# A change to a kernel

A Trainium2 kernel in Tile. Each change is traced through the code before it is run; then its result is given, and at the end why.

## The inputs

From the reference program:

~~~python
D_MODEL = 1024
BATCH = 1
SEQ = 1024
DEPTH = 1
DEC_BATCH = 8
DEC_SEQ = 1
PAST_LEN = 8192
PAGE_SIZE = 128
BRANCH_W = D_MODEL // 2
N_BRANCH = 3
CONV_W = 3
CONV_GROUPS = 8
CHUNK = 128
SGU_HEADS = 8
SGU_HEAD_DIM = BRANCH_W // SGU_HEADS
POOL_WINDOWS = (2, 4, 8, 16)
POOL_GROUPS = len(POOL_WINDOWS)
POOL_GROUP_DIM = BRANCH_W // POOL_GROUPS
POOL_BUF = max(POOL_WINDOWS) - 1
EPS = 1e-6
IN_SIZES = (BRANCH_W, BRANCH_W, BRANCH_W, BRANCH_W,
            BRANCH_W, BRANCH_W, BRANCH_W,
            BRANCH_W, BRANCH_W,
            D_MODEL, D_MODEL, D_MODEL)
IN_COLS = sum(IN_SIZES)
IN_SPLITS = [int(s) for s in np.cumsum(IN_SIZES)[:-1]]
kernel_name = 'hybrid_conv_sgu_pool_decoder_step'
_first_inputs = setup_inputs
_narrow_inputs = setup_inputs
~~~

The reference program's inputs, by name, type and shape:

~~~text
x_prompt: float32 [1, 1024, 1024]
x_sample: float32 [8, 1, 1024]
c_prompt: float32 [1, 1024]
c_sample: float32 [8, 1024]
state_conv: float32 [1, 8, 2, 512]
state_pool: float32 [1, 8, 15, 512]
w_ada: float32 [1, 1024, 3072]
b_ada: float32 [1, 3072]
norm_g: float32 [1, 1024]
w_in: float32 [1, 1024, 7680]
conv_w: float32 [1, 3, 512]
conv_b: float32 [1, 512]
lnv_g: float32 [1, 512]
lnv_b: float32 [1, 512]
sgu_w: float32 [1, 8, 128, 128]
sgu_b: float32 [1, 8, 128]
pool_w: float32 [1, 4, 128, 128]
pool_b: float32 [1, 512]
pool_scale: float32 [1, 512]
w_branch: float32 [1, 3, 512, 1024]
w_out: float32 [1, 1024, 1024]
final_g: float32 [1024]
~~~

## The kernel

This version passes the check below.

~~~python
from contextlib import ExitStack
import numpy as np
import concourse.bass as bass
import concourse.tile as tile
from concourse import mybir
from concourse._compat import with_exitstack
from concourse.masks import make_identity
F32 = mybir.dt.float32
F32R = mybir.dt.float32r
AF = mybir.ActivationFunctionType
ALU = mybir.AluOpType
AX = mybir.AxisListType
P = 128
D = 1024
W = 512
SEQ = 1024
NS = 8
T = SEQ + NS
CN = 344
NC = T // CN
KD = D // P
KW = W // P
NH = 8
EPS = 1e-6
SLOT = 1040
NSLOT = 47
NG1 = 6
EARLY = 2
HP, HS = SEQ // 2, NS // 2
H = HP + HS
HC = H // 2
GC = ((0, HP, 4), (HP, HP, 4), (SEQ, NS, 1))
NB = 6
BS = H // NB
ORDER = (0, 4, 1, 5, 2, 6, 3, 7)
OUTER = (4, 5, 6, 7, 2, 3)
REST = (0, 1)
OC = ((128, 388, 4), (644, 388, 4), (0, 256, 2))
OE = 128
WIN = (2, 4, 8, 16)
def f32(ap):
    return ap.bitcast(F32)
@with_exitstack
def hybrid_step_kernel(ctx: ExitStack, tc: tile.TileContext, ins, outs):
    nc = tc.nc
    ctx.enter_context(tc.manual_schedule())
    cp = ctx.enter_context(tc.tile_pool(name="const", bufs=1))
    sp = ctx.enter_context(tc.tile_pool(name="slots", bufs=NSLOT))
    sm = ctx.enter_context(tc.tile_pool(name="small", bufs=2))
    pp = ctx.enter_context(tc.tile_pool(name="psum", bufs=8, space=bass.MemoryType.PSUM))
    dp = ctx.enter_context(tc.tile_pool(name="spill", bufs=1, space=bass.MemoryType.DRAM))
    def S(name, cols=SLOT, dt=F32, rows=P):
        return sp.tile([rows, cols], dt, tag="T", name=name)
    def S3(name, a, b, dt=F32):
        return sp.tile([P, a, b], dt, tag="T", name=name)
    def DR(name):
        return dp.tile([P, T], F32, tag=name, name=name)
    def halves(ap):
        return ap.rearrange("p (h t) -> p h t", h=2)
    def samples(ap):
        return halves(ap)[:, :, HP:H]
    def by_half(ap):
        return ap.rearrange("p (h t) -> p h t", h=2)
    def PS(name):
        return pp.tile([P, 512], F32, tag="ps", name=name)
    V, A_, G_, PE, Q = nc.vector, nc.scalar, nc.gpsimd, nc.tensor, nc.sync
    def split(src, hi, lo):
        A_.activation(hi, src, AF.Copy)
        V.tensor_tensor(lo, src, f32(hi), ALU.subtract)
    def newton(r, v, q):
        V.tensor_tensor(q, r, r, ALU.mult)
        V.scalar_tensor_tensor(q, q, -0.5, v, ALU.mult, ALU.mult)
        V.scalar_tensor_tensor(r, q, 1.5, r, ALU.add, ALU.mult)
    def chunk(c):
        return slice(c * CN, (c + 1) * CN)
    pk = cp.tile([P, 8 * 9 + 24 + 16], F32, name="pk")
    Q.dma_start(pk, ins["pk"])
    cT = pk[:, 0:72].rearrange("p (k j) -> p k j", k=KD)
    b_ada = pk[:, 72:96]
    norm_g = pk[:, 96:104]
    final_g = pk[:, 104:112]
    ones = cp.tile([P, P], F32, name="ones")
    V.memset(ones, 1.0)
    eps = cp.tile([P, 1], F32, name="eps")
    G_.memset(eps, EPS)
    ident = cp.tile([P, P], F32, name="ident")
    make_identity(nc, ident)
    sel = cp.tile([P, NS], F32, name="sel")
    V.tensor_reduce(sel, ident.rearrange("p (g j) -> p j g", g=4)[:, 0:NS, :], axis=AX.X, op=ALU.add)
    invc = cp.tile([P, 16], F32, name="invc")
    for t in range(16):
        G_.memset(invc[:, t : t + 1], 1.0 / (t + 1))
    sc = cp.tile([P, KD, 32], F32, name="sc")
    V.memset(sc, 0.0)
    warm = cp.tile([P, 1], F32, name="warm")
    A_.activation(warm, ones[:, 0:1], AF.Silu)
    A_.activation(sc[:, :, 0:9], cT, AF.Silu)
    A_.activation(warm, ones[:, 0:1], AF.Sqrt)
    b1 = cp.tile([P, KD], F32, name="b1")
    V.tensor_scalar_add(b1, b_ada[:, 8:16], 1.0)
    Ac = cp.tile([P, KD, 9], F32, name="Ac")
    Sc = cp.tile([P, KD, 9], F32, name="Sc")
    gt = cp.tile([P, KD, 9], F32, name="gt")
    hs = cp.tile([P, KD, 32], F32, name="hs")
    G_.memset(hs, 0.0)
    hhi = [S(f"hhi{k}", T, F32R) for k in range(KD)]
    hlo = [S(f"hlo{k}", T, F32R) for k in range(KD)]
    xh = {}
    xsm = cp.tile([P, KD, NS], F32, name="xsm")
    def cols_of(hf):
        return slice(H * hf, H * hf + H)
    def load_x(k):
        xh[k] = S(f"x{k}", T)
        for hf in range(2):
            Q.dma_start(xh[k][:, H * hf : H * hf + HP], ins[f"xT{hf}"][:, k, :])
        G_.tensor_copy(samples(xh[k]), xsm[:, k, :].rearrange("p (h t) -> p h t", h=2))
    def load_ada(k):
        t = [S3(f"ada{k}_{h}", 4, 256) for h in range(2)]
        for h in range(2):
            Q.dma_start(t[h], ins["ada"][k, :, 4 * h : 4 * h + 4, :])
        return t
    bv = {}
    NV = SEQ // P
    def load_wbv(i):
        k = ORDER[i]
        if i % 2 == 0:
            bv["pair"] = S3(f"bvr{i}", 2, W)
        bv["raw", k] = bv["pair"][:, i % 2, :]
        Q.dma_start(bv["raw", k], ins["wbv"][:, k, :])
    def split_wbv(i):
        k = ORDER[i]
        w = bv["w", k] = S3(f"bvw{k}", 2, W, F32R)
        A_.activation(w[:, 0, :], bv["raw", k], AF.Copy)
        return lambda: V.tensor_tensor(w[:, 1, :], bv["raw", k], f32(w[:, 0, :]), ALU.subtract)
    def row_sums(ps, sq, n, nb, start, stop):
        bs = n // nb
        for b in range(nb):
            PE.matmul(ps[:bs, b : b + 1], lhsT=sq[:, b * bs : (b + 1) * bs], rhs=ones[:, 0:1], start=start and b == 0,
                      stop=stop, skip_group_check=True)
    def sum_squares():
        ps = [PS(f"ss{hf}") for hf in range(2)]
        sq = {}
        for i, k in enumerate(ORDER):
            sq[i] = S(f"sq{k}", T)
            if i < KD - 1:
                A_.activation(sq[i], xh[k], AF.Square)
                if 0 < i < KD - 2:
                    V.tensor_tensor(sq[i], sq[i], sq.pop(i - 1), ALU.add)
                warm_up(6)
        for hf in (1, 0):
            A_.activation(sq[i][:, cols_of(hf)], xh[k][:, cols_of(hf)], AF.Square)
        for hf in (1, 0):
            c = cols_of(hf)
            V.tensor_tensor(sq[i - 1][:, c], sq[i - 1][:, c], sq[i - 2][:, c], ALU.add)
            V.tensor_tensor(sq[i][:, c], sq[i][:, c], sq[i - 1][:, c], ALU.add)
            row_sums(ps[hf], sq[i][:, c], H, NB, True, True)
        return ps
    def rsqrt_mean(name, ps, n, nb):
        bs = n // nb
        v, r, q = (sm.tile([P, 8], F32, tag=f"rm{i}", name=f"rm{i}{name}")[:bs, :nb] for i in range(3))
        V.tensor_scalar(v, ps[:bs, :nb], 1.0 / D, EPS, ALU.mult, ALU.add)
        A_.activation(r, ps[:bs, :nb], AF.Sqrt, scale=1.0 / D, bias=eps[:bs])
        V.reciprocal(r, r)
        newton(r, v, q)
        dg = S(f"dg{name}", n)
        V.tensor_tensor(dg[:bs].rearrange("p (b t) -> p b t", b=nb),
                        ident[:bs, :bs].rearrange("p (o t) -> p o t", o=1).to_broadcast([bs, nb, bs]),
                        r.rearrange("p (b o) -> p b o", o=1).to_broadcast([bs, nb, bs]), ALU.mult)
        return dg
    def spread(name, dg, n, nb):
        bs = n // nb
        ps = PS(f"sp{name}")
        PE.matmul(ps[:, :n], lhsT=ones[:bs, :], rhs=dg[:bs, :n], start=True, stop=True)
        return ps[:, :n]
    rs_ = {"B": S("rB", T)}
    def rstd_all(hf, dg):
        return [spread(f"x{hf}{s}", dg[:, s * HC : (s + 1) * HC], HC, NB // 2) for s in range(2)]
    def rstd_keep(hf, ps):
        for s in range(2):
            A_.activation(rs_["B"][:, H * hf + HC * s : H * hf + HC * s + HC], ps[s], AF.Copy)
    def h_norm_first(k, hf, ps):
        for s in range(2):
            c = slice(H * hf + HC * s, H * hf + HC * s + HC)
            V.tensor_tensor(xh[k][:, c], xh[k][:, c], ps[s], ALU.mult)
    def h_norm(k, c):
        V.tensor_tensor(xh[k][:, c], xh[k][:, c], rs_["B"][:, c], ALU.mult)
    def h_mod(k, h0, h1):
        x = halves(xh[k])[:, h0:h1, :]
        a, b, s = x[:, :, 0:HP], x[:, :, HP:H], slice(1 + HS * h0, 1 + HS * h1)
        sam = lambda t: t.rearrange("p (h t) -> p h t", t=HS)
        A_.activation(a, a, AF.Identity, scale=Ac[:, k, 0:1], bias=Sc[:, k, 0:1])
        G_.tensor_tensor(b, b, sam(Ac[:, k, s]), ALU.mult)
        G_.tensor_tensor(b, b, sam(Sc[:, k, s]), ALU.add)
        G_.tensor_copy(sam(hs[:, k, HS * h0 : HS * h1]), b)
        A_.activation(halves(hhi[k])[:, h0:h1, :], x, AF.Copy)
    def h_lo(k, h0, h1):
        c = slice(H * h0, H * h1)
        V.tensor_tensor(hlo[k][:, c], xh[k][:, c], f32(hhi[k][:, c]), ALU.subtract)
    def ada_mm(k, t):
        ps = PS(f"pada{k}")
        for r in range(2):
            for g in range(4):
                kk = 4 * r + g
                PE.matmul(ps[32 * g : 32 * g + 32, :256], lhsT=sc[:, kk, :], rhs=t[r][:, g, :],
                          start=r == 0, stop=r == 1)
        sb = sm.tile([P, 256], F32, tag="adap", name=f"adap{k}")
        A_.activation(sb, ps[:, :256], AF.Copy)
        return sb, ps[:, 256:512]
    def ada_tr(k, sb, ps):
        for h in range(2):
            PE.transpose(ps[:, h * P : (h + 1) * P], sb[:, h * P : (h + 1) * P], ident)
        s = sm.tile([P, 2, 9], F32, tag="adas", name=f"adas{k}")
        V.tensor_reduce(s, ps.rearrange("p (h g j) -> p h j g", h=2, g=4)[:, :, 0:9, :],
                        axis=AX.X, op=ALU.add)
        V.tensor_scalar(Sc[:, k, :], s[:, 0, :], b_ada[:, k : k + 1], None, ALU.add)
        V.tensor_scalar(Ac[:, k, :], s[:, 1, :], b1[:, k : k + 1], norm_g[:, k : k + 1], ALU.add, ALU.mult)
    def warm_up(n):
        ps = PS("warm") if n else None
        for i in range(n):
            PE.matmul(ps[:, :P], lhsT=ones, rhs=ones, start=True, stop=True)
    tt = {}
    def t_steps(k):
        a, b = xh[k], xh[k + 4]
        def first():
            if k % 2 == 0:
                tt["f", k // 2] = S3(f"t1f{k}", 2, H)
            G_.tensor_tensor(tt["f", k // 2][:, k % 2, :], a[:, H:], a[:, :H], ALU.subtract)
            G_.tensor_tensor(b[:, H:], b[:, H:], a[:, H:], ALU.subtract)
        def hi(n, t):
            tt[n, k] = S3(f"t{n}_{k}", 2, H, F32R)
            A_.activation(tt[n, k][:, 0, :], t, AF.Copy)
        def lo(n, t):
            V.tensor_tensor(tt[n, k][:, 1, :], t, f32(tt[n, k][:, 0, :]), ALU.subtract)
        t3, t2, t4 = b[:, H:], a[:, :H], b[:, :H]
        def second():
            V.tensor_tensor(t2, t3, a[:, :H], ALU.add)
            hi(3, t3)
            hi(2, t2)
        def third():
            V.tensor_tensor(t4, t4, t2, ALU.subtract)
            hi(4, t4)
        def fourth():
            lo(4, t4)
            del xh[k], xh[k + 4]
        return [first, second, lambda: lo(3, t3), third, lambda: lo(2, t2), fourth]
    def t1_split():
        for k in range(KW):
            split(tt["f", k // 2][:, k % 2, :], hhi[k][:, H:], hlo[k][:, H:])
        del tt["f", 0], tt["f", 1]
    vacc = {}
    def v_mm(i, k, start, stop):
        c0 = i * P + HS * (i >= NV // 2)
        w, lh, ll = bv["w", k], hhi[k][:, c0 : c0 + P], hlo[k][:, c0 : c0 + P]
        PE.matmul(vacc[i], lhsT=lh, rhs=w[:, 0, :], start=start, stop=False)
        PE.matmul(vacc[i], lhsT=lh, rhs=w[:, 1, :], start=False, stop=False)
        PE.matmul(vacc[i], lhsT=ll, rhs=w[:, 0, :], start=False, stop=stop)
    warm_up(13)
    Q.dma_start(xsm, ins["xT2"])
    for k in ORDER:
        load_x(k)
    ada = {}
    for i in range(3):
        load_wbv(i)
        ada[i] = load_ada(ORDER[i])
    every = slice(0, T)
    ss = sum_squares()
    dg = {1: rsqrt_mean("x1", ss[1], H, NB)}
    w_lo = {0: split_wbv(0)}
    dg[0] = rsqrt_mean("x0", ss[0], H, NB)
    sb = {0: ada_mm(ORDER[0], ada.pop(0))}
    w_lo.pop(0)()
    sp_ = {1: rstd_all(1, dg[1])}
    h_norm_first(ORDER[0], 1, sp_[1])
    ada_tr(ORDER[0], *sb.pop(0))
    sp_[0] = rstd_all(0, dg[0])
    h_mod(ORDER[0], 1, 2)
    h_norm_first(ORDER[0], 0, sp_[0])
    rstd_keep(1, sp_.pop(1))
    h_mod(ORDER[0], 0, 1)
    rstd_keep(0, sp_.pop(0))
    h_lo(ORDER[0], 1, 2)
    h_lo(ORDER[0], 0, 1)
    h_norm(ORDER[1], every)
    sb[1] = ada_mm(ORDER[1], ada.pop(1))
    w_lo[1] = split_wbv(1)
    for i in OUTER:
        vacc[i] = PS(f"v{i}")
    t_todo = []
    def t_next(n):
        for f in t_todo[:n]:
            f()
        del t_todo[:n]
    for i in range(KD):
        k = ORDER[i]
        if i + 2 < KD:
            ada[i + 2] = load_ada(ORDER[i + 2])
            load_wbv(i + 2)
        if i % 2:
            t_todo += t_steps(ORDER[i - 1])
        if i == 0:
            for j in OUTER[:3]:
                v_mm(j, k, True, False)
        if i + 1 < KD:
            n = ORDER[i + 1]
            ada_tr(n, *sb.pop(i + 1))
            h_mod(n, 0, 2)
            w_lo.pop(i + 1)()
        if i:
            for j in OUTER[:3]:
                v_mm(j, k, False, i == KD - 1)
        if i + 2 < KD:
            sb[i + 2] = ada_mm(ORDER[i + 2], ada.pop(i + 2))
            w_lo[i + 2] = split_wbv(i + 2)
            h_norm(ORDER[i + 2], every)
        t_next(1 if i + 2 < KD else 2)
        if i + 1 < KD:
            h_lo(n, 0, 2)
        for j in OUTER[3:]:
            v_mm(j, k, i == 0, i == KD - 1)
        t_next(1)
    del rs_["B"], bv["pair"]
    dg = ss = None
    t_next(2)
    jobs = []
    behind = []
    class Job:
        def __init__(self, dma=None, split=None, mm=None, post=None, dur=0.0, ahead=(34.0, 23.0)):
            self.dma, self.split, self.mm, self.post = dma, split, mm, post
            self.dur, self.ahead = dur, ahead
            jobs.append(self)
    def later(cost, f):
        behind.append((cost, f))
    def do_behind(room=None):
        while behind and (room is None or room > 0):
            cost, f = behind.pop(0)
            f()
            if room is not None:
                room -= cost
    def wjob(name, src, parts, kk, rhs, post, share=None, idx=0, ahead=(34.0, 23.0)):
        st = share if share is not None else {}
        def dma():
            if "raw" in st:
                return
            st["raw"] = S(f"{name}r", parts * kk * P)
            Q.dma_start(st["raw"], src)
        def spl():
            if "hi" in st:
                return
            st["hi"] = S(f"{name}h", parts * kk * P, F32R)
            st["lo"] = S(f"{name}l", parts * kk * P, F32R)
            split(st["raw"], st["hi"], st["lo"])
        def mm():
            rhi, rlo = rhs()
            ps = [PS(f"{name}{idx}p{c}") for c in range(NC)]
            for k in range(kk):
                f = slice((idx * kk + k) * P, (idx * kk + k + 1) * P)
                for c in range(NC):
                    PE.matmul(ps[c][:, :CN], lhsT=st["hi"][:, f], rhs=rhi[k][:, chunk(c)], start=k == 0, stop=False)
                for c in range(NC):
                    PE.matmul(ps[c][:, :CN], lhsT=st["hi"][:, f], rhs=rlo[k][:, chunk(c)], start=False, stop=False)
                for c in range(NC):
                    PE.matmul(ps[c][:, :CN], lhsT=st["lo"][:, f], rhs=rhi[k][:, chunk(c)], start=False,
                              stop=k == kk - 1)
            st["ps", idx] = [p[:, :CN] for p in ps]
        Job(dma, spl, mm, lambda: post(st["ps", idx]), dur=kk * NC * 3 * 0.157, ahead=ahead)
    y_d = {(br, j): DR(f"yd{br}_{j}") for br in range(3) for j in range(KW)}
    sig_d = {(br, m): DR(f"sd{br}_{m}") for br in range(3) for m in range(KD)}
    def finish_y(y, br, j):
        Q.dma_start(y_d[br, j], y)
    def b_block(n, k, cols):
        if n in ("B11", "T1"):
            c = slice(cols.start + H * (n == "T1"), cols.stop + H * (n == "T1"))
            return hhi[k][:, c], hlo[k][:, c]
        if n in ("B21", "B22"):
            c = slice(cols.start + H * (n == "B22"), cols.stop + H * (n == "B22"))
            return hhi[k + KW][:, c], hlo[k + KW][:, c]
        return tt[n, k][:, 0, cols], tt[n, k][:, 1, cols]
    def pair_jobs(name, n1, n2, post, o1=None, after=None, early_b21=False):
        st = {}
        cs = [slice(i * HC, (i + 1) * HC) for i in range(2)]
        def dma():
            for x, n in (("a", n1), ("b", n2)):
                st[x] = S(f"{name}{x}", KD * P)
                if n >= 0:
                    Q.dma_start(st[x], ins["win"][n])
                else:
                    Q.dma_start(st[x].rearrange("p (k f) -> p k f", k=KD),
                                ins["w1"][:, :, (-n - 1) * P : -n * P].rearrange("k p f -> p k f"))
        def spl(blk, src):
            def f():
                a, b = st["a"], st["b"]
                if blk == "T1":
                    s = st["s"] = S3(f"{name}s", 2, W)
                    V.tensor_tensor(s[:, 0, :], b[:, :W], b[:, W:], ALU.add)
                    V.tensor_tensor(s[:, 1, :], s[:, 0, :], a[:, :W], ALU.subtract)
                if blk == 3:
                    V.tensor_tensor(b[:, :W], a[:, :W], b[:, :W], ALU.subtract)
                if blk == "B22":
                    V.tensor_tensor(a[:, W:], a[:, W:], st["s"][:, 1, :], ALU.subtract)
                w = st["w", blk] = S3(f"{name}w{blk}", 2, W, F32R)
                split(src(), w[:, 0, :], w[:, 1, :])
            return f
        def mm(bank, blk, start, stop):
            def f():
                w = st["w", blk]
                for s in range(2):
                    if start:
                        st[bank, s] = PS(f"{name}{bank}{s}")
                    o = st[bank, s][:, :HC]
                    for k in range(KW):
                        bh, bl = b_block(blk, k, cs[s])
                        f_ = slice(k * P, (k + 1) * P)
                        PE.matmul(o, lhsT=w[:, 0, f_], rhs=bh, start=start and k == 0, stop=False,
                                  skip_group_check=True)
                        PE.matmul(o, lhsT=w[:, 0, f_], rhs=bl, start=False, stop=False, skip_group_check=True)
                        PE.matmul(o, lhsT=w[:, 1, f_], rhs=bh, start=False, stop=stop and k == KW - 1,
                                  skip_group_check=True)
                del st["w", blk]
            return f
        def snap(bank, to):
            def f():
                st[to] = S(f"{name}{to}", H)
                for s in range(2):
                    A_.activation(st[to][:, cs[s]], st[bank, s][:, :HC], AF.Copy)
            return f
        def first(half, bank, other):
            def f():
                if "O1" not in st and o1 is None:
                    st["O1"] = S(f"{name}o1", T)
                for s in range(2):
                    ps, x = st[bank, s][:, :HC], st[other][:, cs[s]]
                    if o1 is None:
                        V.tensor_tensor(st["O1"][:, half * H + s * HC : half * H + (s + 1) * HC], ps, x, ALU.add)
                    else:
                        o1(half, s, ps, x)
                    del st[bank, s]
                del st[other]
            return f
        def second():
            st["O2"] = S(f"{name}o2", T)
            for s in range(2):
                V.tensor_tensor(st["O2"][:, H + s * HC : H + (s + 1) * HC], st["B1", s][:, :HC], st["p5"][:, cs[s]],
                                ALU.add)
            del st["p5"]
        def last():
            post(st.pop("O1", None), st.pop("O2"), [st.pop(("B1", s))[:, :HC] for s in range(2)])
            st.clear()
        a = lambda h: (lambda: st["a"][:, h * W : (h + 1) * W])
        b = lambda h: (lambda: st["b"][:, h * W : (h + 1) * W])
        sm_ = lambda h: (lambda: st["s"][:, h, :])
        steps = [
            (a(0), "B1", "B11", True, False, snap("B1", "p1")),
            (sm_(0), "B5", "T1", True, False, snap("B5", "p5")),
            (sm_(1), "B1", 2, False, False, snap("B1", "u2")),
            (a(1), "B2", "B21", True, True, first(0, "B2", "p1")),
            (b(0), "B1", 3, False, False, second),
            (a(1), "B5", "B22", False, True, first(1, "B5", "u2")),
            (b(1), "B1", 4, False, True, last),
        ]
        if early_b21:
            steps.insert(1, steps.pop(3))
        for i, (src, bank, blk, start, stop, do) in enumerate(steps):
            Job(dma if i == 0 else None, spl(blk, src), mm(bank, blk, start, stop), do, dur=2.85,
                ahead=(24.0, 12.0 if early_b21 and i == 0 else 6.0))
            if after and i in after:
                after[i]()
    vstat = cp.tile([P, NV + 1, 2], F32, name="vstat")
    def bv_dma2():
        bv["g"] = S3("lnv", 2, W)
        Q.dma_start(bv["g"][:, 0, :], ins["lnv_g"].partition_broadcast(P))
        Q.dma_start(bv["g"][:, 1, :], ins["lnv_b"].partition_broadcast(P))
        bv["ws"] = S3("ws", NH, P)
        Q.dma_start(bv["ws"], ins["wsT"])
        G_.affine_select(out=bv["ws"], in_=bv["ws"], pattern=[[0, NH], [1, P]], compare_op=ALU.is_ge,
                         fill=0.0, base=0, channel_multiplier=-1)
        bv["bias2"] = S3("sgub", 8, P)
        bv["bias"] = bv["bias2"][:, 0:4, :]
        bv["col"] = cp.tile([P, 2, KW], F32, name="lnvc")
        for i, x in enumerate(("lnv_g", "lnv_b")):
            Q.dma_start(bv["col"][:, i, :], ins[x].rearrange("(g p) -> p g", p=P))
        bv["w00"] = cp.tile([P, 4], F32, name="w00")
        for e in range(2):
            rows = slice(64 * e, 64 * e + 64)
            Q.dma_start(bv["bias"][rows], ins["sgu_b"].rearrange("(g e) t -> e g t", e=2)[e].partition_broadcast(64))
            Q.dma_start(bv["w00"][rows], ins["w00"][e].partition_broadcast(64))
    stat = []
    def v_keep(i):
        if ("v", i // 2) not in bv:
            bv["v", i // 2] = S3(f"v{i // 2}", 2, W)
        A_.activation(bv["v", i // 2][:, i % 2, :], vacc.pop(i), AF.Gelu_apprx_tanh)
        if i in REST:
            for j in range(NV):
                if ("v", j // 2) in bv and j not in stat:
                    stat.append(j)
                    later(1.3, lambda j=j: v_stat(j, bv["v", j // 2][:, j % 2, :], P))
    def rest_job():
        def mm():
            for i in REST:
                vacc[i] = PS(f"v{i}")
            for k in ORDER:
                for i in REST:
                    v_mm(i, k, k == ORDER[0], k == ORDER[-1])
                del bv["w", k]
        def post():
            for i in REST:
                v_keep(i)
            later(0.6, v_scale)
            for j in range(NV):
                later(1.3, lambda j=j: v_norm_t(j))
        Job(small_dma, None, mm, post, dur=11.2)
    def v_scale():
        rs = bv["rs"] = v_rsqrt(0, NV, P)
        nm = bv["nm"] = sm.tile([P, NV], F32, tag="nm", name="nm")
        V.scalar_tensor_tensor(nm, vstat[:, 0:NV, 0], -1.0, rs, ALU.mult, ALU.mult)
    def after_h():
        for i in OUTER:
            v_keep(i)
        t_next(len(t_todo))
        t1_split()
        bvs_mm()
    def v_stat(i, v, n):
        b6 = sm.tile([P, 6], F32, tag="bn", name=f"bn{i}")
        V.bn_stats(b6[:n], v)
        V.bn_aggr(vstat[:n, i, :], b6[:n])
    def v_rsqrt(i0, m, n):
        va, rs, q = (sm.tile([P, NV], F32, tag=f"vn{j}", name=f"vn{j}_{i0}")[:n, :m] for j in range(3))
        V.tensor_scalar(va, vstat[:n, i0 : i0 + m, 1], EPS, None, ALU.add)
        A_.activation(rs, va, AF.Sqrt)
        V.reciprocal(rs, rs)
        newton(rs, va, q)
        return rs
    def v_norm(i, v, rs, n):
        V.tensor_scalar(v, v, vstat[:n, i, 0:1], rs, ALU.subtract, ALU.mult)
        V.tensor_tensor(v, v, bv["g"][:n, 0, :], ALU.mult)
        V.tensor_tensor(v, v, bv["g"][:n, 1, :], ALU.add)
    def v_norm_t(i):
        v, j = bv["v", i // 2][:, i % 2, :], slice(i, i + 1)
        A_.activation(v, v, AF.Identity, scale=bv["rs"][:, j], bias=bv["nm"][:, j])
        if i == NV - 1:
            vp = S("v_p", W)
            later(0.7, lambda: V.tensor_tensor(vp, v, bv["g"][:, 0, :], ALU.mult))
            def keep():
                V.tensor_tensor(vp, vp, bv["g"][:, 1, :], ALU.add)
                Q.dma_start(outs["v_p"], vp)
            later(0.7, keep)
    def mix_bias():
        ps = PS("rows")
        for g in range(KW):
            for e in range(2):
                PE.matmul(ps[64 * e : 64 * e + 64, g * P : (g + 1) * P], lhsT=ones[:, 0:64], rhs=bv["ws"][:, 2 * g + e, :],
                          start=True, stop=True)
        b = bv["mb"] = bv["bias2"][:, 4:8, :]
        for g in range(KW):
            V.scalar_tensor_tensor(b[:, g, :], ps[:, g * P : (g + 1) * P], bv["col"][:, 1, g : g + 1], bv["bias"][:, g, :],
                                   ALU.mult, ALU.add)
    def bvs_mm():
        ps = PS("bvs")
        for r in range(2):
            for g in range(4):
                kk = 4 * r + g
                PE.matmul(ps[32 * g : 32 * g + 32, :], lhsT=hs[:, kk, :], rhs=bv["raw", kk],
                          start=r == 0, stop=r == 1)
        bv["vv"] = S3("vsamples", 2, W)
        A_.activation(bv["vv"][:, 0, :], ps, AF.Copy)
        for k in range(KD):
            del bv["raw", k]
    def bvs_sum():
        bv["ps"] = PS("bvs2")
        PE.matmul(bv["ps"][:NS], lhsT=sel, rhs=bv["vv"][:, 0, :], start=True, stop=True)
    def bvs_post():
        bv["vs"] = bv["vv"][:NS, 1, :]
        A_.activation(bv["vs"], bv["ps"][:NS], AF.Gelu_apprx_tanh)
        v_stat(NV, bv["vs"], NS)
        v_norm(NV, bv["vs"], v_rsqrt(NV, 1, NS), NS)
        Q.dma_start(outs["v_s"], bv["vs"])
    mix, done = {}, {}
    def sgu_job(g):
        st = {}
        def mm():
            for hf in range(2):
                ps = st[hf] = PS(f"mix{g}_{hf}")
                for c in range(4):
                    ch = 4 * hf + c
                    for e in range(2):
                        v = bv["v", ch // 2][:, ch % 2, g * P + 64 * e : g * P + 64 * e + 64]
                        PE.matmul(ps[64 * e : 64 * e + 64, c * P : (c + 1) * P], lhsT=v,
                                  rhs=bv["ws"][:, 2 * g + e, :], start=True, stop=True)
            st["s"] = PS(f"vsT{g}")
            PE.transpose(st["s"][:, :NS], bv["vs"][:, g * P : (g + 1) * P], ident[:NS, :NS])
        def post():
            m = mix[g] = S(f"mix{g}", T)
            for hf in range(2):
                V.scalar_tensor_tensor(m[:, H * hf : H * hf + HP].rearrange("p (c t) -> p c t", c=4),
                                       st[hf].rearrange("p (c t) -> p c t", c=4), bv["col"][:, 0, g : g + 1],
                                       bv["mb"][:, g : g + 1, :].to_broadcast([P, 4, P]), ALU.mult, ALU.add)
            V.tensor_scalar(samples(m), by_half(st["s"][:, :NS]), bv["w00"][:, g : g + 1], bv["bias"][:, g, 0:1],
                            ALU.mult, ALU.add)
            if g == KW - 1:
                later(0.5, small_copy)
                for x in [x for x in bv if x not in ("col", "w00")]:
                    del bv[x]
        Job(None, None, mm, post, dur=1.9)
    def b_pair(name, n, i, func):
        def post(o0, o1, ps):
            for c in range(2):
                A_.activation(o1[:, c * HC : (c + 1) * HC], ps[c], func)
            A_.activation(o1[:, H:], o1[:, H:], func)
            A_.activation(o0, o0, func)
            for j, o in enumerate((o0, o1)):
                later(1.3, lambda o=o, g=2 * i + j: y_b(g, o))
        return f"{name}{i}", n[0], n[1], post
    def y_b(g, o):
        V.tensor_tensor(mix[g], mix[g], o, ALU.mult)
        done[g] = done.get(g, 0) + 1
        if done[g] == 2:
            finish_y(mix.pop(g), 1, g)
    pk2 = cp.tile([P, 24], F32, name="pk2")
    stc = cp.tile([P, 4, NS, 2], F32, name="stc")
    stp = cp.tile([P, 4, NS, 15], F32, name="stp")
    cnew_p = cp.tile([P, 4, 2], F32, name="cnew_p")
    cnew_s = cp.tile([P, 4, NS, 2], F32, name="cnew_s")
    pnew_p = cp.tile([P, 4, 15], F32, name="pnew_p")
    pnew_s = cp.tile([P, 4, NS, 15], F32, name="pnew_s")
    conv_w = lambda j, t: pk2[:, 3 * j + t : 3 * j + t + 1]
    conv_b = pk2[:, 12:16]
    pool_b = pk2[:, 16:20]
    pool_s = pk2[:, 20:24]
    def small_dma():
        Q.dma_start(pk2, ins["pk2"])
        Q.dma_start(stc, ins["stc"])
        Q.dma_start(stp, ins["stp"])
    def small_copy():
        V.tensor_copy(cnew_s[:, :, :, 0], stc[:, :, :, 1])
        V.tensor_copy(pnew_s[:, :, :, 0:14], stp[:, :, :, 1:15])
    def a_pairs(j, n):
        st = {}
        def conv(z):
            def keep():
                V.tensor_copy(cnew_p[:, j, :], z[:, H + HP - 2 : H + HP])
                V.tensor_copy(cnew_s[:, j, :, 1].rearrange("p (h t) -> p h t", h=2), samples(z))
                st["cv"] = S(f"cv{j}", T)
                V.tensor_scalar(st["cv"], z, conv_w(j, 2), conv_b[:, j : j + 1], ALU.mult, ALU.add)
            def tap(t, s):
                cv = st["cv"]
                zh, ch = halves(z), halves(cv)
                V.scalar_tensor_tensor(ch[:, :, s:HP], zh[:, :, 0 : HP - s], conv_w(j, t), ch[:, :, s:HP], ALU.mult,
                                       ALU.add)
                V.scalar_tensor_tensor(cv[:, H : H + s], z[:, HP - s : HP], conv_w(j, t), cv[:, H : H + s], ALU.mult,
                                       ALU.add)
                V.scalar_tensor_tensor(samples(cv), by_half(stc[:, j, :, t]), conv_w(j, t), samples(cv), ALU.mult,
                                       ALU.add)
            later(1.1, keep)
            later(1.5, lambda: tap(1, 1))
            later(1.5, lambda: tap(0, 2))
        def post_z(ac, ah, ps):
            z = ac
            for i in range(2):
                c = slice(i * HC, (i + 1) * HC)
                V.tensor_tensor(z[:, c], ps[i], ac[:, c], ALU.mult)
            later(0.7, lambda: V.tensor_tensor(z[:, H:], ah[:, H:], z[:, H:], ALU.mult))
            conv(z)
        def post_g(ab, ag, ps):
            for i in range(2):
                A_.activation(ag[:, i * HC : (i + 1) * HC], ps[i], AF.Silu)
            A_.activation(ag[:, H:], ag[:, H:], AF.Silu)
            def gate():
                V.tensor_tensor(ab, ab, st.pop("cv"), ALU.mult)
            def keep():
                V.tensor_tensor(ab, ab, ag, ALU.mult)
                finish_y(ab, 0, j)
                if j == KW - 1:
                    Q.dma_start(outs["conv_p"], cnew_p)
                    Q.dma_start(outs["conv_s"], cnew_s)
            later(1.3, gate)
            later(1.3, keep)
        return (f"az{j}", n, n + 1, post_z), (f"ag{j}", n + 2, n + 3, post_g)
    def c_pair(g, n):
        st = {}
        w = WIN[g]
        def o1(half, s, ps, x):
            if "xc" not in st:
                st["xc"] = S(f"xc{g}")
                G_.memset(st["xc"][:, 0:16], 0.0)
                st["xs"] = sm.tile([P, NS], F32, tag="xs", name=f"xs{g}")
            m = HC - HS * s
            c0 = 16 + HP * half + HC * s
            V.tensor_tensor(st["xc"][:, c0 : c0 + m], ps[:, :m], x[:, :m], ALU.add)
            if s:
                V.tensor_tensor(st["xs"][:, HS * half : HS * half + HS], ps[:, m:], x[:, m:], ALU.add)
        def post(_, cg, ps):
            for i in range(2):
                A_.activation(cg[:, i * HC : (i + 1) * HC], ps[i], AF.Silu)
            A_.activation(cg[:, H:], cg[:, H:], AF.Silu)
            st["sg"] = cg
            xc, xs_ = st["xc"], st["xs"]
            box = {"s": xc, "sh": 1}
            def keep():
                V.tensor_copy(pnew_p[:, g, :], xc[:, 16 + SEQ - 15 : 16 + SEQ])
                V.tensor_copy(pnew_s[:, g, :, 14], xs_)
            def double():
                s, sh = box["s"], box["sh"]
                n = S(f"s{g}_{sh}")
                lo = 2 * sh - 1
                V.tensor_tensor(n[:, lo:SLOT], s[:, lo:SLOT], s[:, lo - sh : SLOT - sh], ALU.add)
                box["s"], box["sh"] = n, 2 * sh
            def mean():
                s = box.pop("s")
                pm = st["pm"] = S(f"pm{g}", T)
                V.scalar_tensor_tensor(halves(pm)[:, :, 0:HP], by_half(s[:, 16:SLOT]), 1.0 / w, by_half(xc[:, 16:SLOT]),
                                       ALU.mult, ALU.subtract)
                V.tensor_tensor(pm[:, 0 : w - 1], s[:, 16 : 15 + w], invc[:, 0 : w - 1], ALU.mult)
                V.tensor_tensor(pm[:, 0 : w - 1], pm[:, 0 : w - 1], xc[:, 16 : 15 + w], ALU.subtract)
            def mean_s():
                rd = sm.tile([P, NS], F32, tag="rd", name=f"rd{g}")
                V.tensor_reduce(rd, stp[:, g, :, 16 - w : 15], axis=AX.X, op=ALU.add)
                V.tensor_tensor(rd, rd, xs_, ALU.add)
                V.scalar_tensor_tensor(samples(st["pm"]), by_half(rd), 1.0 / w, by_half(xs_), ALU.mult, ALU.subtract)
                st.pop("xc")
            def split_pm():
                st["hi"] = S(f"pmh{g}", T, F32R)
                st["lo"] = S(f"pml{g}", T, F32R)
                split(st.pop("pm"), st["hi"], st["lo"])
            later(0.3, keep)
            for _ in range(g + 1):
                later(1.3, double)
            later(1.5, mean)
            later(0.5, mean_s)
            later(1.3, split_pm)
        def post_p(ps):
            y = S(f"yc{g}", T)
            for c in range(NC):
                V.tensor_scalar(y[:, chunk(c)], ps[c], pool_b[:, g : g + 1], pool_s[:, g : g + 1], ALU.add, ALU.mult)
            def keep():
                V.tensor_tensor(y, y, st.pop("sg"), ALU.mult)
                finish_y(y, 2, g)
                if g == KW - 1:
                    Q.dma_start(outs["pool_p"], pnew_p)
                    Q.dma_start(outs["pool_s"], pnew_s)
            later(1.3, keep)
        def rhs():
            while "hi" not in st:
                behind.pop(0)[1]()
            return [st["hi"]], [st["lo"]]
        return (f"cx{g}", n, n + 1, post, o1), post_p, rhs
    acc = {}
    mhi, mlo = {}, {}
    def split_merged(m):
        mhi[m] = S(f"mh{m}", T, F32R)
        mlo[m] = S(f"ml{m}", T, F32R)
        split(acc.pop(m), mhi[m], mlo[m])
    def gate_pair(br, i, n):
        def post(g0, g1, ps):
            for c in range(2):
                A_.activation(g1[:, c * HC : (c + 1) * HC], ps[c], AF.Sigmoid)
            A_.activation(g1[:, H:], g1[:, H:], AF.Sigmoid)
            A_.activation(g0, g0, AF.Sigmoid)
            Q.dma_start(sig_d[br, 2 * i], g0)
            Q.dma_start(sig_d[br, 2 * i + 1], g1)
        return f"g{br}_{i}", n, n + 1, post
    yhi, ylo = {}, {}
    def merge_jobs(n, br):
        share = {}
        ys = {}
        def y_dma():
            do_behind()
            for j in range(KW):
                ys[j] = S(f"yr{br}_{j}", T)
                Q.dma_start(ys[j], y_d[br, j])
        def y_split():
            for j in range(KW):
                yhi[br, j] = S(f"yh{br}_{j}", T, F32R)
                ylo[br, j] = S(f"yl{br}_{j}", T, F32R)
                split(ys.pop(j), yhi[br, j], ylo[br, j])
        Job(y_dma, y_split, ahead=(20.0, 8.0) if n == 0 else (40.0, 18.0))
        for m in range(KD):
            st = {}
            def s_dma(st=st, m=m):
                st["s"] = S(f"sig{br}_{m}", T)
                Q.dma_start(st["s"], sig_d[br, m])
            def post_p(ps, st=st, m=m):
                s = st.pop("s")
                if n == 0:
                    a = acc[m] = S(f"acc{m}", T)
                    for c in range(NC):
                        V.tensor_tensor(a[:, chunk(c)], ps[c], s[:, chunk(c)], ALU.mult)
                else:
                    for c in range(NC):
                        V.tensor_tensor(s[:, chunk(c)], ps[c], s[:, chunk(c)], ALU.mult)
                    V.tensor_tensor(acc[m], acc[m], s, ALU.add)
                if n == 2 and m < EARLY:
                    split_merged(m)
            if m % 2 == 0:
                share = {}
            Job(s_dma, ahead=(17.0, 0.0))
            wjob(f"p{br}_{m // 2}", ins["wbr"][br, m // 2], 2, KW,
                 lambda: ([yhi[br, j] for j in range(KW)], [ylo[br, j] for j in range(KW)]),
                 post_p, share, m % 2, ahead=(18.0, 12.0))
    def gate_job(b):
        st = {}
        def dma():
            st["raw"] = [S3(f"gr{b}_{i}", 2, 512) for i in range(4)]
            for i in range(4):
                Q.dma_start(st["raw"][i], ins["ada_g"][:, 2 * i : 2 * i + 2, 512 * b : 512 * b + 512])
        def mm():
            ps = PS(f"pg{b}")
            for r in range(2):
                for g in range(4):
                    kk = 4 * r + g
                    PE.matmul(ps[32 * g : 32 * g + 32, :], lhsT=sc[:, kk, :], rhs=st["raw"][kk // 2][:, kk % 2, :],
                              start=r == 0, stop=r == 1)
            st["p"] = S(f"gp{b}", 512)
            A_.activation(st["p"], ps, AF.Copy)
            st["raw"] = None
        def mm2():
            ps = PS(f"pgt{b}")
            for i in range(4):
                PE.transpose(ps[:, i * P : (i + 1) * P], st["p"][:, i * P : (i + 1) * P], ident)
            s = sm.tile([P, 4, 9], F32, tag="gs", name=f"gs{b}")
            V.tensor_reduce(s, ps.rearrange("p (f g j) -> p f j g", f=4, g=4)[:, :, 0:9, :], axis=AX.X, op=ALU.add)
            bg = b_ada[:, 16 + 4 * b : 20 + 4 * b].rearrange("p (f o) -> p f o", o=1)
            V.tensor_tensor(gt[:, 4 * b : 4 * b + 4, :], s, bg.to_broadcast([P, 4, 9]), ALU.add)
        Job(dma=dma, mm=mm, dur=2.0, ahead=(12.0, 0.0))
        return lambda: Job(mm=mm2, dur=0.5)
    after_h()
    rest_job()
    jobs[0].post = lambda p=jobs[0].post: (bv_dma2(), p())
    cj = [c_pair(g, 34 + 2 * g) for g in range(KW)]
    gates = [gate_pair(1, i, 18 + 2 * i) for i in range(KW)] + [gate_pair(0, i, 26 + 2 * i) for i in range(KW)]
    gates += [gate_pair(2, i, 42 + 2 * i) for i in range(KW)]
    pw = {}
    mixing = {i + 2: lambda i=i: sgu_job(i) for i in range(KW)}
    mixing[0] = lambda: Job(mm=lambda: (bvs_sum(), mix_bias()), post=bvs_post, dur=1.5)
    pairs = [(gates.pop(0), None), (gates.pop(0), None)]
    pairs += [(b_pair("u", (-1 - 2 * i, -2 - 2 * i), i, AF.Gelu_apprx_tanh), (mixing, None)[i]) for i in range(2)]
    pairs += [(b_pair("bg", ((-5, -6), (0, 1))[i], i, AF.Silu), None) for i in range(2)]
    for j in range(KW):
        pairs += [(x, None) for x in a_pairs(j, 2 + 4 * j)]
    for g in range(KW):
        pairs.append((cj[g][0], None))
        def pw_job(g=g):
            wjob("pw", ins["pw"], 4, 1, cj[g][2], cj[g][1], pw, g, ahead=(14.0, 6.0))
        pairs.append((gates.pop(0), None))
        pairs.append((gates.pop(0), {0: pw_job}))
    pairs += [(x, None) for x in gates]
    for i, (args, after) in enumerate(pairs):
        pair_jobs(*args, after=after, early_b21=i == 0)
    merge_jobs(0, 1)
    g2 = [gate_job(0)]
    g2.append(gate_job(1))
    merge_jobs(1, 0)
    for f in g2:
        f()
    merge_jobs(2, 2)
    wo_h, wo_l, xr, oacc = {}, {}, {}, {}
    def split_part(m, cols):
        split(acc[m][:, cols], mhi[m][:, cols], mlo[m][:, cols])
    def split_first(m):
        if m >= EARLY:
            mhi[m] = S(f"mh{m}", T, F32R)
            mlo[m] = S(f"ml{m}", T, F32R)
            split_part(m, slice(0, H))
    def split_rest(m):
        if m >= EARLY:
            split_part(m, slice(H, T))
            del acc[m]
    def o_mm3(o, f, k, cols, start, stop):
        w = slice(f * P, (f + 1) * P)
        PE.matmul(o, lhsT=wo_h[k][:, w], rhs=cols(mhi[k]), start=start, stop=False)
        PE.matmul(o, lhsT=wo_h[k][:, w], rhs=cols(mlo[k]), start=False, stop=False)
        PE.matmul(o, lhsT=wo_l[k][:, w], rhs=cols(mhi[k]), start=False, stop=stop)
    def o_cols(c, ap):
        if c < len(OC) - 1:
            return ap[:, OC[c][0] : OC[c][0] + OC[c][1]]
        return halves(ap)[:, :, 0:OE]
    def o_like(c, ap):
        return ap if c < len(OC) - 1 else by_half(ap)
    def o_job(k):
        st = {}
        def dma():
            st["raw"] = S(f"wor{k}", D)
            Q.dma_start(st["raw"], ins["wo"][k])
        def spl():
            wo_h[k] = S(f"woh{k}", D, F32R)
            wo_l[k] = S(f"wol{k}", D, F32R)
            split(st.pop("raw"), wo_h[k], wo_l[k])
            if k == 1:
                split_first(EARLY)
        def mm():
            if k + EARLY + 1 < KD:
                split_first(k + EARLY + 1)
            for f in range(KD):
                if k == 0:
                    oacc[f] = PS(f"o0_{f}")
                o_mm3(oacc[f][:, : OC[0][1]], f, k, lambda x: o_cols(0, x), k == 0, k == KD - 1)
        def post():
            for f in (2 * k - 4, 2 * k - 3):
                if 0 <= f < KD:
                    xr[f] = S(f"xr{f}", T)
                    Q.dma_start(halves(xr[f])[:, :, 0:HP], by_half(ins["xf"][f, :, 0:SEQ]))
                    Q.dma_start(samples(xr[f]), by_half(ins["xf"][f, :, SEQ:T]))
            split_rest(k)
        Job(dma, spl, mm, post, dur=4.3, ahead=(16.0, 9.5))
    for k in range(KD):
        o_job(k)
    begins = [0.0]
    for j in jobs:
        begins.append(begins[-1] + j.dur)
    ahead = {"dma": 0, "split": 0}
    def run_ahead(i, what, n, upto=None):
        while ahead[what] < len(jobs):
            j = ahead[what]
            f = getattr(jobs[j], what)
            if upto is not None:
                if j > upto:
                    return
            elif f and j > i and begins[j] - begins[i] > jobs[j].ahead[n]:
                return
            ahead[what] += 1
            if f:
                if what == "split":
                    run_ahead(i, "dma", 0, j)
                f()
    for i, job in enumerate(jobs):
        run_ahead(i, "dma", 0)
        run_ahead(i, "split", 1)
        if job.mm:
            job.mm()
        do_behind(0.45 * job.dur)
        if job.post:
            job.post()
    ssq, yz = {}, {}
    def o_post(c, f, ps):
        n = OC[c][1]
        x = o_cols(c, xr[f])
        ps = o_like(c, ps)
        if c < len(OC) - 1:
            m = n - HS
            V.scalar_tensor_tensor(x[:, :m], ps[:, :m], gt[:, f, 0:1], x[:, :m], ALU.mult, ALU.add)
            t = sm.tile([P, HS], F32, tag="gx", name=f"gx{f}")
            V.tensor_tensor(t, ps[:, m:n], gt[:, f, 1 + HS * c : 1 + HS * c + HS], ALU.mult)
            V.tensor_tensor(x[:, m:], x[:, m:], t, ALU.add)
        else:
            V.scalar_tensor_tensor(x, ps, gt[:, f, 0:1], x, ALU.mult, ALU.add)
        if c == len(OC) - 1 and f in (4, 5):
            yz[f] = S(f"yz{f}", n)
            G_.tensor_scalar(o_like(c, yz[f]), x, final_g[:, f : f + 1], None, ALU.mult)
        if f == 0:
            ssq[c] = S(f"ssq{c}", n)
            A_.activation(o_like(c, ssq[c]), x, AF.Square)
        else:
            sq = sm.tile([P, 512], F32, tag="sq", name=f"osq{c}_{f}")[:, :n]
            A_.activation(o_like(c, sq), x, AF.Square)
            if f < KD - 1:
                V.tensor_tensor(ssq[c], ssq[c], sq, ALU.add)
            else:
                ssq[c] = ssq[c], sq
    def o_norm(c):
        c0, n, nb = OC[c]
        ps = PS(f"ss_o{c}")
        row_sums(ps, ssq[c][0], n, nb, True, False)
        row_sums(ps, ssq[c][1], n, nb, False, True)
        ssq[c] = rsqrt_mean(f"o{c}", ps, n, nb)
    def o_out(c):
        c0, n, nb = OC[c]
        r = spread(f"o{c}", ssq.pop(c), n, nb)
        if c < len(OC) - 1:
            t0 = c0 - HS * c
            for f in range(KD):
                x = o_cols(c, xr[f])
                V.scalar_tensor_tensor(x, x, final_g[:, f : f + 1], r, ALU.mult, ALU.mult)
                Q.dma_start(outs["y"][f, :, t0 : t0 + n - HS], x[:, : n - HS])
                Q.dma_start(outs["y"][f, :, SEQ + HS * c : SEQ + HS * c + HS], x[:, n - HS :])
            return
        rc = S("rc", n)
        A_.activation(rc, r, AF.Copy)
        for f0 in (0, 2, 4, 6):
            yo = S3(f"yo{f0}", 2, n)
            for f in range(f0, f0 + 2):
                y = yo[:, f - f0, :]
                if f in yz:
                    G_.tensor_tensor(y, yz[f], rc, ALU.mult)
                else:
                    V.scalar_tensor_tensor(by_half(y), o_cols(c, xr[f]), final_g[:, f : f + 1], by_half(rc), ALU.mult,
                                           ALU.mult)
            for h in range(2):
                Q.dma_start(outs["y"][f0 : f0 + 2, :, HP * h : HP * h + OE].rearrange("f p t -> p f t"),
                            yo[:, :, OE * h : OE * h + OE])
    for f in range(KD):
        o_post(0, f, oacc.pop(f))
    for c in range(1, len(OC)):
        n = OC[c][1]
        for f in range(KD):
            ps = PS(f"o{c}_{f}")[:, :n]
            for k in range(KD):
                o_mm3(o_like(c, ps), f, k, lambda x, c=c: o_cols(c, x), k == 0, k == KD - 1)
            o_post(c, f, ps)
            if f == 2:
                o_norm(c - 1)
            if f == 3:
                o_out(c - 1)
    o_norm(len(OC) - 1)
    o_out(len(OC) - 1)
def kernel(x_prompt, x_sample, c_prompt, c_sample, state_conv, state_pool, w_ada, b_ada, norm_g, w_in, conv_w,
           conv_b, lnv_g, lnv_b, sgu_w, sgu_b, pool_w, pool_b, pool_scale, w_branch, w_out, final_g):
    import concourse.bacc as _bacc
    from concourse.bass_utils import run_bass_kernel_spmd as _run
    asc = np.ascontiguousarray
    x_prompt, x_sample, c_prompt, c_sample = (np.asarray(a) for a in (x_prompt, x_sample, c_prompt, c_sample))
    state_conv, state_pool, w_ada, b_ada, norm_g, w_in, conv_w, conv_b, lnv_g, lnv_b = (
        np.asarray(a)[0] for a in (state_conv, state_pool, w_ada, b_ada, norm_g, w_in, conv_w, conv_b, lnv_g, lnv_b))
    sgu_w, sgu_b, pool_w, pool_b, pool_scale, w_branch, w_out = (
        np.asarray(a)[0] for a in (sgu_w, sgu_b, pool_w, pool_b, pool_scale, w_branch, w_out))
    final_g = np.asarray(final_g)
    xp, xs = x_prompt[0], x_sample[:, 0]
    def cols(v):
        return v.reshape(-1, P).T
    x_all = np.concatenate([xp, xs], 0)
    c_all = np.concatenate([c_prompt, c_sample], 0)
    wk = w_in.reshape(KD, P, -1)
    def tiles(c0, n):
        return wk[:, :, c0 : c0 + n * P].reshape(KD, P, n, P).transpose(2, 1, 0, 3)
    off = {n: 512 * i for i, n in enumerate(("ab", "ac", "ah", "ag", "bu", "bv", "bg", "cx", "cg"))}
    off |= {"ma": 4608, "mb": 5632, "mc": 6656}
    t = {n: tiles(off[n], 4) for n in ("ab", "ac", "ah", "ag", "bg", "cx", "cg")}
    t |= {n: tiles(off[n], 8) for n in ("ma", "mb", "mc")}
    order = [t["bg"][j] for j in range(NG1 - KW, KW)]
    for j in range(KW):
        order += [t["ac"][j], t["ah"][j], t["ab"][j], t["ag"][j]]
    order += list(t["mb"]) + list(t["ma"])
    for g in range(4):
        order += [t["cx"][g], t["cg"][g]]
    order += list(t["mc"])
    adak = w_ada.reshape(KD, P, 3, KD, P)
    xk = x_all.reshape(T, KD, P)
    arrays = {
        "pk": np.concatenate([c_all.reshape(9, KD, P).transpose(2, 1, 0).reshape(P, 72), cols(b_ada), cols(norm_g),
                              cols(final_g)], 1),
        "pk2": np.concatenate([conv_w.reshape(3, KW, P).transpose(2, 1, 0).reshape(P, 12), cols(conv_b),
                               cols(pool_b), cols(pool_scale)], 1),
        "xf": xk.transpose(1, 2, 0),
        "ada": adak[:, :, 0:2].transpose(3, 1, 0, 2, 4).reshape(KD, P, KD, 2 * P),
        "ada_g": w_ada[:, 2 * D :].reshape(KD, P, D).transpose(1, 0, 2),
        "w1": np.concatenate([wk[:, :, off["bu"] : off["bu"] + W],
                              wk[:, :, off["bg"] : off["bg"] + NG1 * P - W]], 2),
        "win": np.stack(order).reshape(len(order), P, KD * P),
        "wbv": wk[:, :, off["bv"] : off["bv"] + W].transpose(1, 0, 2),
        "wbr": w_branch.reshape(3, KW, P, 4, 2, P).transpose(0, 3, 2, 4, 1, 5).reshape(3, 4, P, 2 * KW * P),
        "wo": w_out.reshape(KD, P, D),
        "pw": pool_w.transpose(1, 0, 2).reshape(P, 4 * P),
        "wsT": sgu_w.transpose(2, 0, 1),
        "w00": sgu_w[:, 0, 0].reshape(4, 2).T,
        "sgu_b": sgu_b,
        "stc": state_conv.reshape(NS, 2, KW, P).transpose(3, 2, 0, 1),
        "stp": state_pool.reshape(NS, 15, KW, P).transpose(3, 2, 0, 1),
        "lnv_g": lnv_g, "lnv_b": lnv_b,
    }
    arrays |= {f"xT{i}": xk[c0 : c0 + n].transpose(2, 1, 0) for i, (c0, n, _) in enumerate(GC)}
    arrays = {f"in_{n}": asc(a) for n, a in arrays.items()}
    shapes = {"y": (KD, P, T), "conv_p": (P, 4, 2), "conv_s": (P, 4, NS, 2), "pool_p": (P, 4, 15),
              "pool_s": (P, 4, NS, 15), "v_p": (P, W), "v_s": (NS, W)}
    nc = _bacc.Bacc("TRN2", target_bir_lowering=False, num_devices=1)
    ins = {n[3:]: nc.dram_tensor(n, a.shape, mybir.dt.from_np(a.dtype), kind="ExternalInput").ap()
           for n, a in arrays.items()}
    outs = {n: nc.dram_tensor(f"out_{n}", s, F32, kind="ExternalOutput").ap() for n, s in shapes.items()}
    with tile.TileContext(nc) as tc:
        hybrid_step_kernel(tc, ins, outs)
    r = _run(nc, [arrays], core_ids=[0]).results[0]
    r = {n: r[f"out_{n}"] for n in shapes}
    y = r["y"].transpose(2, 0, 1).reshape(T, D)
    return (
        y[:SEQ].reshape(1, SEQ, D),
        y[SEQ:].reshape(NS, 1, D),
        r["conv_p"].transpose(2, 1, 0).reshape(1, 1, 2, W),
        r["conv_s"].transpose(2, 3, 1, 0).reshape(1, NS, 2, W),
        r["pool_p"].transpose(2, 1, 0).reshape(1, 1, 15, W),
        r["pool_s"].transpose(2, 3, 1, 0).reshape(1, NS, 15, W),
        r["v_p"].reshape(1, 1, P, W),
        r["v_s"].reshape(1, NS, 1, W),
    )
~~~

## The check

Each version is built for the chip and then run in the instruction-level simulator with its race detector on. The run must end, and the outputs must be finite and agree with the reference within bounds. A version can fail by a data race, a semaphore race, a deadlock, NaN or inf, wrong values, a read of memory that it has not written, or a refusal by the build. The simulator fills memory that was never written with NaN and refuses most reads of bytes that still belong to an earlier tile. Tile gives a tile its slot at its first write; tiles of one tag take their slots in the order in which the code first writes them, while other ready work may be reordered; a deadlock over slots is found when the kernel is built. The race detector takes semaphore waits and drains, with what follows from them, as order. Queue order serves between TensorE's matmuls and transposes, except in the row-tile case below; on another engine it does not order a compute instruction's write after an earlier compute instruction's read, whatever the distance. It also counts as data races, when nothing orders them, two engines on one PSUM bank and 32-partition quadrant, reads included; two matmuls from different row tiles of one tiling mode into one bank and quadrant; and two Pool instructions in which different Q7 cores both read or both write the same 16 partitions, the cores being counted from each operand's start partition. A wait on an engine's compute instruction covers its earlier compute instructions. Most reads of SBUF or PSUM bytes last written under another tensor's name are refused, padding included.

## Change 1, to the kernel above

~~~diff
--- before.py
+++ after.py
@@ -23,7 +23,7 @@
 NH = 8
 EPS = 1e-6
 SLOT = 1040
-NSLOT = 47
+NSLOT = 35
 NG1 = 6
 EARLY = 2
 HP, HS = SEQ // 2, NS // 2
~~~

### Trace

1. The diff has one hunk: `NSLOT = 47` becomes `NSLOT = 35`. It is used only as `bufs` of pool "slots", in which every `S` and `S3` tile shares tag "T". The widest tiles are 1040 columns of 4 bytes, 4160 bytes per partition, so 12 slots fewer frees about 49 KB. PSUM banks, shapes, indices and the other pools are untouched.

2. Is there a space or operand fault? The pool only shrinks, and no operand or instruction changes. This closes. What remains is whether 35 slots cover the tiles that must coexist.

3. Start phase. `load_x` fills 8 slots. The loop over `range(3)` writes raw pairs bvr0 and bvr2 (2) and six ada tiles. `sum_squares` holds about three sq tiles, and `rB`, two dg tiles and bvw follow later. That is about 20 with the first hhi/hlo, so 35 is enough here.

4. Retirement of the x tiles. `t_steps` gives six steps per k, appended at i = 1, 3, 5, 7. `t_next(1 if i + 2 < KD else 2)` plus `t_next(1)` runs two steps per trip through i = 5. Trips 1 to 3 finish all six steps of k = 0, and `del xh[k], xh[k + 4]` drops x0 and x4. Six x tiles remain after i = 3. Trip 4 runs `first` and `second` of k = 1; trip 5 runs `lo(3)` and `third`.

5. Count at the end of i = 4, by last reader:
   - x: 6, still needed by later `h_mod`, `h_lo` or t steps.
   - hhi and hlo for ORDER indices 0 to 5: 12, read later by `b_block`.
   - rB: 1, read by `h_norm(ORDER[7])` in trip 5.
   - raw pairs: 4, since `load_wbv(6)` opened the fourth; `bvs_mm` reads them all.
   - bvw for indices 0 to 6: 7, kept until `del bv["w", k]` in `rest_job`.
   - tt: f0, (3,0), (2,0), (4,0), (3,1), (2,1): 6.

   The sum is 36, one above 35, before the two ada tiles of trip 5.

6. Could something later release a slot without the blocked write? The 36th tile is first written by `hi(2, t2)` through `A_.activation(tt[n, k][:, 0, :], t, AF.Copy)`. VectorE might still reach `h_norm(ORDER[7])` and free rB. That would give back one slot only, so the count has to be followed further.

7. End of i = 5: x 6, hhi and hlo for indices 0 to 6: 14, raw 4, bvw 8 (`split_wbv(7)`), tt 7 with (4,1), rB 1. That is 40, or 39 with rB taken as freed. Who releases the others?
   - bvw tiles are read by `rest_job`'s `v_mm`, behind the `v_mm` of the last loop trips on TensorE. Those read `hhi[7]`, which itself needs a slot of this tag.
   - raw pairs wait for `bvs_mm`, whose `hs` input needs the `h_mod` of ORDER index 7, after the blocked writes.
   - hhi, hlo and tt wait for the pair jobs, still later.
   - x tiles wait for ScalarE copies and steps queued after the blocked one.

   Every holder of a slot depends on an instruction behind the tile that waits, so a cycle exists.

8. Check against the passing constant. After the loop the set is hhi/hlo 16, raw 4, bvw 8, tt 12 once the steps finish, and f tiles 2, which is 42. `v_keep` for `OUTER` adds three pairs (v2, v3, v1), giving 45. That fits within 47, so the counting rule agrees with the version that passes, while 35 misses by ten.

9. Do later phases matter? `rest_job` still needs the 16 hhi/hlo, 12 tt, 8 bvw and 4 v tiles, which is 40, again above 35. `run_ahead` cannot help: it only allocates earlier, and the loop before it is plain straight-line code.

10. Could the shortage appear as stale data or a race instead? A tile takes a slot only after the earlier holder's accessors have finished, so too few slots makes a writer wait and does not overwrite live data. Values and order are not touched before the block.

11. Weighing: the shortage is certain on every schedule, first around trip 4 or 5 of the h loop, where 36 to 40 tiles must coexist in 35 slots. No data race, semaphore change or operand rule comes ahead of it. The forecast is a deadlock over slots of tag "T", found while the kernel is built.

Verdict before the run: it deadlocks (chance of passing: 2 in 100).

### Result

The version deadlocked.

~~~text
DeadlockException: Deadlock detected!
Tile ada7_0_649 (needed by I-651, InstDMACopy from kernel.py::120) is waiting for a slot of tag 'T' of pool 'slots' (bufs=35); all of that tag's slots are held by bvr0_179, bvr2_379, bvr4_488, bvr6_595, bvw0_296, bvw1_413, bvw2_522, bvw3_629, bvw4_367, bvw5_463, bvw6_576, hhi0_114, hhi1_115, hhi2_116, hhi4_118, hhi5_119, hhi6_120, hlo0_122, hlo1_123, hlo2_124, hlo4_126, hlo5_127, hlo6_128, t1f0_466, t2_0_482, t2_1_647, t3_0_480, t3_1_645, t4_0_537, x1_155, x2_163, x3_171, x5_159, x6_167, x7_175.
If the tiles on a line above must be live at the same time, raise bufs= for their tag or give some of them another tag.
  line 1065, in kernel: with tile.TileContext(nc) as tc:
~~~

## Why change 1 failed

Another version passed the same check. Against the failing version:

~~~diff
--- before.py
+++ after.py
@@ -23,7 +23,7 @@
 NH = 8
 EPS = 1e-6
 SLOT = 1040
-NSLOT = 35
+NSLOT = 47
 NG1 = 6
 EARLY = 2
 HP, HS = SEQ // 2, NS // 2
@@ -38,6 +38,7 @@
 OC = ((128, 388, 4), (644, 388, 4), (0, 256, 2))
 OE = 128
 WIN = (2, 4, 8, 16)
+XQ = 6
 def f32(ap):
     return ap.bitcast(F32)
 @with_exitstack
@@ -112,7 +113,8 @@
     def load_x(k):
         xh[k] = S(f"x{k}", T)
         for hf in range(2):
-            Q.dma_start(xh[k][:, H * hf : H * hf + HP], ins[f"xT{hf}"][:, k, :])
+            q = A_ if hf and k in ORDER[:XQ] else Q
+            q.dma_start(xh[k][:, H * hf : H * hf + HP], ins[f"xT{hf}"][:, k, :])
         G_.tensor_copy(samples(xh[k]), xsm[:, k, :].rearrange("p (h t) -> p h t", h=2))
     def load_ada(k):
         t = [S3(f"ada{k}_{h}", 4, 256) for h in range(2)]
~~~

The cause is `NSLOT = 35`, the `bufs` of pool `slots`, whose tiles all carry tag "T". The message lists 35 holders:
- 6 x tiles (x1, x2, x3, x5, x6, x7)
- 6 `hhi` and 6 `hlo`
- 4 `bvr` pairs
- 7 `bvw`
- `t1f0`, `t2_0`, `t3_0`, `t4_0`, `t2_1`, `t3_1`

That is the state after trip i = 4 of the h loop with `rB` already released, which `h_norm(ORDER[7])` on VectorE likely allowed. In trip 5 `load_ada(ORDER[i + 2])` first writes `ada7_0` and finds no slot.

No holder can be freed earlier. The `bvw` tiles are last read in `rest_job`, the `bvr` pairs in `bvs_mm`, `t1f0` in `t1_split`, and `hhi`, `hlo` and the other t tiles in pair jobs. The x tiles wait for the remaining `t_steps`. All of that is written after the blocked load. Tiles of one tag get slots in order of first write, so `ada7_1` and then `hhi3` queue behind `ada7_0`, and with `tc.manual_schedule()` holding each engine to its written order the ring closes.

`NSLOT = 47` in the repair removes the shortage and cures it. The same load stands in the passing kernel, where 12 more slots cover it. The added `XQ` queue choice for x loads allocates nothing under this tag and is unrelated.

On a chip. The build stops while the instructions are being ordered, so no program exists and nothing reaches a chip.

The trace in hindsight. The forecast was right for the real cause. Step 5 decided it: 6 + 12 + 1 + 4 + 7 + 6 = 36, and without `rB` exactly the 35 holders of the message, with the ada tiles of trip 5 next, as the step said. Step 6 left open whether `rB` is released in time. The absence of `rB` from the list, and the presence of `t2_1`, settle that it was, so the tile that waits is `ada7_0`. Step 7 recounts to 6 + 14 + 4 + 8 + 7 = 39, step 8 to 42 and 45, step 9 to 40. Step 8 is false in its peak: `v_keep` comes before the last six t steps, and x3 and x7 are still held when `t4_3` is first written, so 47 tiles coexist. That is exactly the passing constant, and 35 misses it by twelve, not ten. Step 9 lists one tile too many: `v0` is first written in the post of `rest_job`, after the `v_mm` reads that release `bvw` tiles, so of the tiles it lists 39 are held during those reads, still above 35. Step 7 puts all t tiles with the pair jobs, but `t1f0` is last read in `t1_split`. None of these changes the forecast. The "about 20" of step 3 is an estimate, and no step rests on left-out lines. No second fault was named.

To carry over. When `bufs` of a shared tag is cut, count per loop trip the tiles whose last access is written after the next first write of that tag, and drop only those that an engine can still release while that write waits.
